# A change to a kernel

A Trainium2 kernel in Tile for eight cores. Each change is traced through the code before it is run; then its result is given, and at the end why.

## The inputs

From the reference program:

~~~python
D_MODEL = 1024
BATCH = 1
SEQ = 2048
DEPTH = 1
N_MEM = 256
MIX_WIDTH = D_MODEL
CONV_WIDTH = MIX_WIDTH // 2
CONV_GROUPS = 8
CONV_K = 3
GLA_HEADS = 4
GLA_DV = (MIX_WIDTH - CONV_WIDTH) // GLA_HEADS
GLA_DK = GLA_DV // 2
GLA_K_TOTAL = GLA_HEADS * GLA_DK
GLA_V_TOTAL = GLA_HEADS * GLA_DV
GLA_LOWRANK = 16
GLA_GATE_NORM = 16.0
GLA_CHUNK = 64
XA_HEADS = 4
XA_HEAD_DIM = D_MODEL // XA_HEADS
D_FF = 4 * D_MODEL
EPS = 1e-6
SPLITS = [CONV_WIDTH, CONV_WIDTH, CONV_WIDTH,
          GLA_K_TOTAL, GLA_K_TOTAL, GLA_V_TOTAL, GLA_V_TOTAL,
          GLA_LOWRANK, GLA_LOWRANK]
W_IN_COLS = int(sum(SPLITS))
kernel_name = "hybrid_conv_gla_memxattn_encoder_block"
_drawn_inputs = setup_float32
def setup_float32(seed: int = 0) -> dict:
    key = jax.random.key(0)
    ks = jax.random.split(key, 24)
    L, D = DEPTH, D_MODEL
    nrm = lambda k, shape, fan_in: jax.random.normal(k, shape, jnp.float32) * (fan_in ** -0.5)
    gain = lambda k, shape: 1.0 + 0.01 * jax.random.normal(k, shape, jnp.float32)
    bias = lambda k, shape: 0.1 * jax.random.normal(k, shape, jnp.float32)
    return {
        "x": jax.random.normal(ks[0], (BATCH, SEQ, D), jnp.float32),
        "mem": jax.random.normal(ks[1], (BATCH, N_MEM, D), jnp.float32),
        "mix_norm": gain(ks[2], (L, D)),
        "w_in": nrm(ks[3], (L, D, W_IN_COLS), D),
        "conv_w": nrm(ks[4], (L, CONV_K, CONV_WIDTH), CONV_K),
        "conv_norm": gain(ks[5], (L, CONV_WIDTH)),
        "w_af": nrm(ks[6], (L, GLA_LOWRANK, GLA_K_TOTAL), GLA_LOWRANK),
        "b_af": bias(ks[7], (L, GLA_K_TOTAL)),
        "w_ab": nrm(ks[8], (L, GLA_LOWRANK, GLA_K_TOTAL), GLA_LOWRANK),
        "b_ab": bias(ks[9], (L, GLA_K_TOTAL)),
        "gla_norm": gain(ks[10], (L, GLA_DV)),
        "w_out": nrm(ks[11], (L, MIX_WIDTH, D), MIX_WIDTH),
        "xa_norm": gain(ks[12], (L, D)),
        "mem_norm": gain(ks[13], (L, D)),
        "w_xq": nrm(ks[14], (L, D, D), D),
        "w_xkv": nrm(ks[15], (L, D, 2 * D), D),
        "w_xo": nrm(ks[16], (L, D, D), D),
        "mlp_norm": gain(ks[17], (L, D)),
        "w_up": nrm(ks[18], (L, D, D_FF), D),
        "w_down": nrm(ks[19], (L, D_FF, D), D_FF),
        "final_norm": gain(ks[20], (D,)),
    }
def setup_float32(seed=0):
    import zlib
    import numpy as np
    out = dict(_drawn_inputs(seed))
    spreads = {}
    factors = {'mix_norm': 4.293,
     'conv_norm': 8.0,
     'b_af': 5.133,
     'b_ab': 4.993,
     'gla_norm': 8.0,
     'xa_norm': 8.0,
     'mem_norm': 8.0,
     'mlp_norm': 7.247,
     'final_norm': 5.925}
    for name, (base, spread) in spreads.items():
        noise = np.random.default_rng([zlib.crc32(name.encode()), seed]).standard_normal(out[name].shape)
        drawn = base * np.exp(spread * noise) if base else spread * noise
        out[name] = __import__('jax').numpy.asarray(drawn.astype(out[name].dtype))
    for name, factor in factors.items():
        out[name] = (out[name] * factor).astype(out[name].dtype)
    return out
def setup_inputs():
    return {k: jnp.asarray(v).astype(jnp.bfloat16) for k, v in setup_float32(0).items()}
~~~

## The kernel

This version passes the check below.

~~~python
import numpy as np
import concourse.bass as bass
import concourse.tile as tile
from concourse import mybir
BF = mybir.dt.bfloat16
F32 = mybir.dt.float32
FH = mybir.dt.float16
AF = mybir.ActivationFunctionType
OP = mybir.AluOpType
AX = mybir.AxisListType
EPS = 1e-6
T = 256
GROUPS = [list(range(8))]
def input_shard_spec():
    return {}
def bcast(ap, n):
    return ap.unsqueeze(len(ap.shape)).to_broadcast(list(ap.shape) + [n])
def kernel(tc, ins, outs):
    nc = tc.nc
    V, S, G, PE = nc.vector, nc.scalar, nc.gpsimd, nc.tensor
    out = outs[0] if isinstance(outs, (list, tuple)) else outs
    pid = nc.partition_id()
    import ml_dtypes
    bf = ml_dtypes.bfloat16
    ident_np = np.eye(128, dtype=bf)
    ones_np = np.ones((128, 128), dtype=bf)
    blk_np = np.kron(np.eye(2), np.ones((64, 64))).astype(bf)
    cb_np = np.concatenate([ident_np, ones_np, blk_np], axis=1)
    sidx = np.arange(128)[:, None]
    cidx = np.arange(128)[None, :]
    mask_np = np.tile((sidx <= cidx).astype(np.uint16), (1, 4))
    rst = np.ones((128, 512), np.float32)
    rst[:, ::128] = 0.0
    rst8 = np.ones((128, 32), np.float32)
    rst8[:, ::8] = 0.0
    cf_np = np.concatenate([rst, rst8], axis=1)
    pm = np.zeros((8, 128, 36), np.float32)
    for r in range(8):
        for j in range(8):
            pm[r, :, 0 + j] = j < r
            pm[r, :, 8 + j] = j < r
            pm[r, :, 16 + j] = j > r
            pm[r, :, 24 + j] = j > r
        pm[r, 0, 32] = r > 0
        pm[r, 1, 32] = r < 7
    t_id = nc.inline_tensor(np.eye(128, dtype=np.float16), name="cid")
    t_cb = nc.inline_tensor(cb_np, name="cbk")
    t_mask = nc.inline_tensor(mask_np, name="cmask")
    t_cf = nc.inline_tensor(cf_np, name="cfk")
    t_pm = nc.inline_tensor(pm, name="cpm")
    x = ins["x"][0]
    mem = ins["mem"][0]
    W = {k: ins[k][0].rearrange("(k p) n -> p k n", p=128)
         for k in ("w_in", "w_out", "w_xq", "w_xkv", "w_xo", "w_up", "w_down")}
    from contextlib import ExitStack
    with ExitStack() as es:
        cst = es.enter_context(tc.tile_pool(name="cst", bufs=1))
        wp = es.enter_context(tc.tile_pool(name="wp", bufs=8))
        big = es.enter_context(tc.tile_pool(name="big", bufs=1))
        wk = es.enter_context(tc.tile_pool(name="wk", bufs=2))
        ps = es.enter_context(tc.tile_pool(name="ps", bufs=8, space=bass.MemoryType.PSUM))
        def psum(shape, dt=F32, name="bank"):
            return ps.tile(shape, dt, tag="bank", name=name)
        xt = big.tile([128, 2, 1024], BF, tag="k4", bufs=8, name="xt")
        xh = big.tile([2, 1024], BF, name="xh")
        for b in range(2):
            nc.sync.dma_start(out=xt[:, b, :], in_=x[bass.ds(pid * 256 + b * 128, 128), :])
        xv = x.rearrange("(r t) d -> r t d", r=8)
        cbk = cst.tile([128, 384], BF, name="cbk")
        S.dma_start(out=cbk[:], in_=t_cb[:])
        idh = cst.tile([128, 128], FH, name="idh")
        S.dma_start(out=idh[:], in_=t_id[:])
        ident, ones, blk1 = cbk[:, 0:128], cbk[:, 128:256], cbk[:, 256:384]
        gb = cst.tile([128, 64], BF, name="gb")
        gf = cst.tile([128, 64], F32, name="gf")
        def colvec(ap1d):
            return ap1d.rearrange("(k p) -> p k", p=128)
        def small(eng, off, n, src):
            with nc.allow_non_contiguous_dma(reason="small parameter vectors"):
                eng.dma_start(out=gb[:, off:off + n], in_=src)
        small(S, 0, 8, colvec(ins["mix_norm"][0]))
        pmt = cst.tile([128, 36], F32, name="pmt")
        G.dma_start(out=xh[0:1, :], in_=xv[bass.ds((pid + 7) % 8, 1), 255, :])
        G.dma_start(out=xh[1:2, :], in_=xv[bass.ds((pid + 1) % 8, 1), 0, :])
        G.dma_start(out=pmt[:], in_=t_pm[bass.ds(pid, 1), :, :].rearrange("a p f -> (a p) f"))
        def wchunk(key, k0, k1, c0, c1, eng=nc.sync):
            n = (k1 - k0) * (c1 - c0)
            t = wp.tile([128, n], BF, tag="w", name="w_" + key)
            v = t[:].rearrange("p (k n) -> p k n", k=k1 - k0)
            eng.dma_start(out=v, in_=W[key][:, k0:k1, c0:c1])
            return v
        wlr = cst.tile([128, 8, 32], BF, name="wlr")
        nc.sync.dma_start(out=wlr[:], in_=W["w_in"][:, :, 3072:3104])
        w_qk = wchunk("w_in", 0, 8, 1536, 2048)
        w_v = wchunk("w_in", 0, 8, 2048, 2560)
        wab = cst.tile([32, 512], BF, name="wab")
        V.memset(wab[:], 0.0)
        S.dma_start(out=wab[0:16, 0:256], in_=ins["w_af"][0])
        S.dma_start(out=wab[16:32, 256:512], in_=ins["w_ab"][0])
        small(S, 8, 2, colvec(ins["b_af"][0]))
        small(S, 10, 2, colvec(ins["b_ab"][0]))
        cfk = cst.tile([128, 544], F32, name="cfk")
        G.dma_start(out=cfk[:], in_=t_cf[:])
        maskt = cst.tile([128, 512], mybir.dt.uint16, name="maskt")
        G.dma_start(out=maskt[:], in_=t_mask[:])
        memt = big.tile([128, 2, 1024], BF, tag="k4", bufs=8, name="memt")
        nc.sync.dma_start(out=memt[:], in_=mem.rearrange("(b p) d -> p b d", p=128))
        wkv = cst.tile([128, 8, 256], BF, name="wkv")
        nc.sync.dma_start(out=wkv[:, :, 0:128], in_=W["w_xkv"][:, :, bass.ds(pid * 128, 128)])
        nc.sync.dma_start(out=wkv[:, :, 128:256], in_=W["w_xkv"][:, :, bass.ds(pid * 128 + 1024, 128)])
        small(G, 12, 8, colvec(ins["mem_norm"][0]))
        small(G, 20, 4, colvec(ins["conv_w"][0, 0]))
        small(G, 24, 4, colvec(ins["conv_w"][0, 1]))
        small(G, 28, 4, colvec(ins["conv_w"][0, 2]))
        small(G, 32, 4, colvec(ins["conv_norm"][0]))
        small(G, 36, 1, colvec(ins["gla_norm"][0]))
        small(G, 37, 8, colvec(ins["xa_norm"][0]))
        small(G, 45, 8, colvec(ins["mlp_norm"][0]))
        gfin = cst.tile([128, 1024], BF, name="gfin")
        G.dma_start(out=gfin[:], in_=ins["final_norm"][:].unsqueeze(0).to_broadcast([128, 1024]))
        w_cc = wchunk("w_in", 0, 8, 512, 1024)
        w_cu = wchunk("w_in", 0, 8, 1024, 1536)
        w_cb = wchunk("w_in", 0, 8, 0, 512)
        w_g = wchunk("w_in", 0, 8, 2560, 3072)
        w_o = [wchunk("w_out", 0, 4, 0, 1024), wchunk("w_out", 4, 8, 0, 1024)]
        w_q2 = [wchunk("w_xq", 0, 8, 512 * i, 512 * i + 512) for i in range(2)]
        w_xo = [wchunk("w_xo", 0, 8, 512 * i, 512 * i + 512) for i in range(2)]
        w_up = [wchunk("w_up", 0, 8, 512 * i, 512 * i + 512) for i in range(8)]
        w_dn = [wchunk("w_down", 4 * i, 4 * i + 4, 0, 1024) for i in range(8)]
        V.tensor_copy(gf[:, 0:12], gb[:, 0:12])
        V.tensor_copy(gf[:, 12:53], gb[:, 12:53])
        g_mix, g_mem, g_conv, g_gla = gf[:, 0:8], gf[:, 12:20], gf[:, 32:36], gf[:, 36:37]
        g_xa, g_mlp = gf[:, 37:45], gf[:, 45:53]
        epst = cst.tile([128, 1], F32, name="epst")
        V.memset(epst[:], EPS)
        def rms_scaled(dst, xap, n, width, mask=None):
            junk = wk.tile([128, 1024], BF, tag="w2k", name="junk", bufs=6)
            ss = wk.tile([128, 1], F32, tag="ss", name="ss")
            S.activation(junk[:n, :width], xap, AF.Square, accum_out=ss[:n])
            S.activation(ss[:n], ss[:n], AF.Ln, scale=1.0 / width, bias=epst[:n])
            r = wk.tile([128, 1], F32, tag="ssr", name="ssr")
            S.activation(r[:n], ss[:n], AF.Exp, scale=-0.5)
            if mask is None:
                V.tensor_scalar(dst, xap, r[:n], None, OP.mult)
            else:
                V.tensor_scalar(dst, xap, r[:n], mask, OP.mult, OP.mult)
        hT = big.tile([128, 8, 258], FH, tag="k4", bufs=8, name="hT")
        def norm_T(xap, dst, g):
            xs = wk.tile([128, 1024], FH, tag="w2k", name="xs", bufs=6)
            rms_scaled(xs[:], xap, 128, 1024)
            p = psum([128, 8, 128], FH)
            for k in range(8):
                PE.transpose(p[:, k, :], xs[:, k * 128:k * 128 + 128], idh[:])
            for h in range(2):
                hs = slice(h * 4, h * 4 + 4)
                V.tensor_tensor(dst[:, hs, :], p[:, hs, :], bcast(g[:, hs], 128), OP.mult)
        for b in range(2):
            norm_T(xt[:, b, :], hT[:, :, 1 + b * 128:129 + b * 128], g_mix)
        xhs = big.tile([2, 1024], FH, name="xhs")
        rms_scaled(xhs[:], xh[:], 2, 1024, mask=pmt[0:2, 32:33])
        p = psum([128, 8, 2], FH)
        for k in range(8):
            PE.transpose(p[:, k, :], xhs[:, k * 128:k * 128 + 128], idh[0:2, 0:2])
        V.tensor_tensor(hT[:, :, 0:258:257], p[:], bcast(g_mix, 2), OP.mult)
        def proj(p_ap, w, c0, n, rhs, nk=8):
            for k in range(nk):
                PE.matmul(p_ap, lhsT=w[:, k, c0:c0 + n], rhs=rhs(k), start=(k == 0), stop=(k == nk - 1))
        own = lambda k: hT[:, k, 1:257]
        plr = psum([32, 256])
        proj(plr[:], wlr, 0, 32, own)
        lr = big.tile([32, 256], BF, name="lr")
        S.copy(lr[:], plr[:])
        gwork = big.tile([128, 16, 256], F32, tag="k16a", name="gwork")
        la = gwork[:, 0:4, :]
        mn = gwork[:, 4:8, :]
        for dd in range(2):
            pz = psum([128, 2, 256])
            for t in range(2):
                PE.matmul(pz[:, t, :], lhsT=wab[:, dd * 256 + t * 128:dd * 256 + t * 128 + 128], rhs=lr[:], start=True, stop=True)
            for t in range(2):
                i = dd * 2 + t
                bias = gf[:, 8 + i:9 + i]
                S.activation(la[:, i, :], pz[:, t, :], AF.Abs, bias=bias)
                V.tensor_scalar(mn[:, i, :], pz[:, t, :], bias, 0.0, OP.add, OP.min)
            sl = slice(dd * 2, dd * 2 + 2)
            S.activation(la[:, sl, :], la[:, sl, :], AF.Exp, scale=-1.0)
            S.activation(la[:, sl, :], la[:, sl, :], AF.Ln, bias=1.0)
            V.tensor_tensor(la[:, sl, :], mn[:, sl, :], la[:, sl, :], OP.subtract)
        pk = psum([128, 2, 256])
        for t in range(2):
            proj(pk[:, t, :], w_qk, 256 + t * 128, 128, own)
        kT = big.tile([128, 2, 256], FH, name="kT")
        S.copy(kT[:], pk[:])
        vt = big.tile([128, 2, 512], FH, name="vt")
        for b in range(2):
            pv = psum([128, 512])
            for k in range(8):
                PE.matmul(pv[:], lhsT=hT[:, k, 1 + b * 128:129 + b * 128], rhs=w_v[:, k, :], start=(k == 0), stop=(k == 7))
            S.copy(vt[:, b, :], pv[:])
        pre = gwork[:, 8:12, :]
        pc = gwork[:, 12:16, :]
        for dd in range(2):
            sl = slice(dd * 2, dd * 2 + 2)
            f2 = lambda t_: t_[:, sl, :].rearrange("p a b -> p (a b)")
            V.tensor_tensor_scan(f2(pre), cfk[:, 0:512], f2(la), 0.0, OP.mult, OP.add)
        pre4 = pre[:].rearrange("p i (b t) -> p (i b) t", b=2)
        pc4 = pc[:].rearrange("p i (b t) -> p (i b) t", b=2)
        la4 = la[:].rearrange("p i (b t) -> p (i b) t", b=2)
        bcm = lambda sl: pre4[:, sl, 63:64].to_broadcast([128, 4, 128])
        V.tensor_tensor(pc4[:, 0:4, :], pre4[:, 0:4, :], bcm(slice(0, 4)), OP.subtract)
        V.tensor_tensor(la4[:, 4:8, :], pre4[:, 4:8, :], la4[:, 4:8, :], OP.subtract)
        V.tensor_tensor(pc4[:, 4:8, :], la4[:, 4:8, :], bcm(slice(4, 8)), OP.subtract)
        ek = big.tile([128, 4, 256], F32, tag="k4", bufs=8, name="ek")
        eq = big.tile([128, 4, 256], F32, tag="k4", bufs=8, name="eq")
        s16 = 1.0 / 16.0
        S.activation(ek[:, 0:2, :], pc[:, 0:2, :], AF.Exp, scale=-s16)
        S.activation(ek[:, 2:4, :], pc[:, 2:4, :], AF.Exp, scale=s16)
        a1 = cst.tile([128, 8], F32, name="a1")
        a2 = cst.tile([128, 8], F32, name="a2")
        dcy = cst.tile([128, 8], F32, name="dcy")
        tmp8 = cst.tile([128, 8], F32, name="tmp8")
        V.tensor_tensor(tmp8[:].unsqueeze(2), pre4[:, :, 127:128], pre4[:, :, 63:64], OP.subtract)
        S.activation(a1[:].unsqueeze(2), pre4[:, :, 63:64], AF.Exp, scale=s16)
        S.activation(a2[:], tmp8[:], AF.Exp, scale=s16)
        V.tensor_tensor(dcy[:], a1[:], a2[:], OP.mult)
        kd = big.tile([128, 4, 256], BF, name="kd")
        for dd in range(2):
            sl = slice(dd * 2, dd * 2 + 2)
            V.tensor_tensor(kd[:, sl, :], kT[:], ek[:, sl, :], OP.mult)
        pq = psum([128, 2, 256])
        for t in range(2):
            proj(pq[:, t, :], w_qk, t * 128, 128, own)
        qT = big.tile([128, 2, 256], FH, name="qT")
        S.activation(qT[:], pq[:], AF.Copy, scale=0.125)
        kdt = big.tile([128, 8, 128], BF, name="kdt")
        pkt = psum([128, 8, 128], BF)
        kd8 = kd[:].rearrange("p i (b t) -> p (i b) t", b=2)
        for i in range(8):
            PE.transpose(pkt[:, i, :], kd8[:, i, :], ident)
        S.copy(kdt[:, 0:4, :], pkt[:, 0:4, :])
        V.tensor_copy(kdt[:, 4:8, :], pkt[:, 4:8, :])
        U = big.tile([128, 8, 128], F32, tag="k4", bufs=8, name="U")
        payf = big.tile([128, 264], F32, name="pay")
        pay = payf[:, 0:256].bitcast(BF)
        logd = payf[:, 256:264]
        for dd in range(2):
            pu = psum([128, 4, 128])
            for j in range(4):
                i = dd * 4 + j
                t, b = j // 2, j % 2
                for e in range(2):
                    h = t * 2 + e
                    PE.matmul(pu[e * 64:e * 64 + 64, j, :], lhsT=kdt[:, i, e * 64:e * 64 + 64],
                              rhs=vt[:, b, h * 128:h * 128 + 128], start=True, stop=True)
            usc = a2 if dd == 0 else a1
            V.tensor_tensor(U[:, dd * 4:dd * 4 + 4, :], pu[:], bcast(usc[:, dd * 4:dd * 4 + 4], 128), OP.mult)
        for dd in range(2):
            for t in range(2):
                i0 = dd * 4 + t * 2
                near, far = (i0, i0 + 1) if dd == 0 else (i0 + 1, i0)
                o = (dd * 2 + t) * 128
                V.scalar_tensor_tensor(pay[:, o:o + 128], U[:, near, :], dcy[:, far:far + 1], U[:, far, :], OP.mult, OP.add)
        V.tensor_tensor(logd[:, 0:4].unsqueeze(2), pre4[:, 0:8:2, 127:128], pre4[:, 1:8:2, 127:128], OP.add)
        V.memset(logd[:, 4:8], 0.0)
        rallf = big.tile([128, 8, 264], F32, tag="k8a", name="rall")
        rall = rallf[:].bitcast(BF)
        with tc.collective(replica_groups=GROUPS, shared_outs=[rallf[:]], sems=1) as cc:
            (recv,) = cc.sems
            inc = cc.remote_dma_broadcast_einops(rallf[:], payf[:], remote_sem=recv, repeat="R p f -> S p R f")
            cc.wait_inc(recv, inc, acquire=[rallf[:]])
        S.activation(eq[:, 0:2, :], pc[:, 0:2, :], AF.Exp, scale=s16)
        S.activation(eq[:, 2:4, :], pc[:, 2:4, :], AF.Exp, scale=-s16)
        qd = big.tile([128, 4, 256], BF, name="qd")
        for dd in range(2):
            sl = slice(dd * 2, dd * 2 + 2)
            V.tensor_tensor(qd[:, sl, :], qT[:], eq[:, sl, :], OP.mult)
        mT = big.tile([128, 8, 256], FH, tag="k4", bufs=8, name="mT")
        for b in range(2):
            norm_T(memt[:, b, :], mT[:, :, b * 128:b * 128 + 128], g_mem)
        kv = big.tile([128, 512], FH, name="kv")
        pkm = psum([128, 512])
        proj(pkm[:, 0:256], wkv, 0, 128, lambda k: mT[:, k, :])
        for b in range(2):
            for k in range(8):
                PE.matmul(pkm[:, 256 + b * 128:384 + b * 128], lhsT=mT[:, k, b * 128:b * 128 + 128], rhs=wkv[:, k, 128:256],
                          start=(k == 0), stop=(k == 7))
        S.copy(kv[:], pkm[:])
        kva = big.tile([128, 8, 512], FH, tag="k8b", name="kva")
        with tc.collective(replica_groups=GROUPS, shared_outs=[kva[:]], sems=1) as cc:
            (recv,) = cc.sems
            inc = cc.remote_dma_broadcast_einops(kva[:], kv[:], remote_sem=recv, repeat="R p f -> S p R f")
            cc.wait_inc(recv, inc, acquire=[kva[:]])
        yT = big.tile([128, 8, 256], FH, tag="k4", bufs=8, name="yT")
        full = lambda k: hT[:, k, :]
        for h in range(2):
            yc = wk.tile([128, 2, 256], F32, tag="w2k", name="yc", bufs=6)
            for t2 in range(2):
                t = h * 2 + t2
                pcu = psum([128, 258])
                proj(pcu[:], w_cu, t * 128, 128, full)
                cu = wk.tile([128, 258], FH, tag="w1k", name="cu", bufs=8)
                S.copy(cu[:], pcu[:])
                pcc = psum([128, 258])
                proj(pcc[:], w_cc, t * 128, 128, full)
                hp = wk.tile([128, 258], F32, tag="w1k", name="hp", bufs=8)
                V.tensor_tensor(hp[:], pcc[:], cu[:], OP.mult)
                acc = wk.tile([128, 256], F32, tag="w1k", name="acc", bufs=8)
                V.tensor_scalar(acc[:], hp[:, 0:256], gf[:, 20 + t:21 + t], None, OP.mult)
                V.scalar_tensor_tensor(acc[:], hp[:, 1:257], gf[:, 24 + t:25 + t], acc[:], OP.mult, OP.add)
                V.scalar_tensor_tensor(acc[:], hp[:, 2:258], gf[:, 28 + t:29 + t], acc[:], OP.mult, OP.add)
                pcb = psum([128, 256])
                proj(pcb[:], w_cb, t * 128, 128, own)
                V.tensor_tensor(yc[:, t2, :], pcb[:], acc[:], OP.mult)
            sq = wk.tile([128, 2, 256], BF, tag="w1k", name="sq", bufs=8)
            S.activation(sq[:], yc[:], AF.Square)
            pss = psum([128, 512])
            PE.matmul(pss[:], lhsT=blk1, rhs=sq[:].rearrange("p a b -> p (a b)"), start=True, stop=True)
            l = wk.tile([128, 2, 256], F32, tag="w2k", name="rl", bufs=6)
            lf = l[:].rearrange("p a b -> p (a b)")
            S.activation(lf, pss[:], AF.Ln, scale=1.0 / 64, bias=epst[:])
            S.activation(lf, lf, AF.Exp, scale=-0.5)
            for t2 in range(2):
                t = h * 2 + t2
                V.scalar_tensor_tensor(yT[:, t, :], yc[:, t2, :], g_conv[:, t:t + 1], l[:, t2, :], OP.mult, OP.mult)
        sg = big.tile([128, 4, 256], FH, name="sg")
        for h in range(2):
            pg = psum([128, 2, 256])
            for t2 in range(2):
                proj(pg[:, t2, :], w_g, (h * 2 + t2) * 128, 128, own)
            S.activation(sg[:, h * 2:h * 2 + 2, :], pg[:], AF.Silu)
        V.tensor_scalar(sg[:], sg[:], g_gla, None, OP.mult)
        po = [psum([128, 2, 2, 128], name=f"po{e}") for e in range(2)]
        for e in range(2):
            sl = slice(e * 64, e * 64 + 64)
            for b in range(2):
                pa = psum([128, 2, 2, 128])
                for dd in range(2):
                    for t in range(2):
                        PE.matmul(pa[:, dd, t, :], lhsT=kd8[sl, dd * 4 + t * 2 + b, :],
                                  rhs=qd[sl, dd * 2 + t, b * 128:b * 128 + 128], start=True, stop=True)
                at = wk.tile([128, 2, 128], FH, tag="w1k", name="at", bufs=8)
                S.copy(at[:], pa[:, 1, :, :])
                V.copy_predicated(at[:].rearrange("p a b -> p (a b)"), maskt[:, 0:256], pa[:, 0, :, :].rearrange("p a b -> p (a b)"))
                for t in range(2):
                    h = t * 2 + e
                    first = b == 0 and t == 0
                    PE.matmul(po[e][:, t, b, :], lhsT=vt[:, b, h * 128:h * 128 + 128], rhs=at[:, t, :],
                              start=first, stop=False, skip_group_check=not first)
        wgt = cst.tile([128, 32], F32, name="wgt")
        lall = cst.tile([128, 32], F32, name="lall")
        incl = cst.tile([128, 32], F32, name="incl")
        ld = rallf[:, :, 256:260]
        lall3 = lall[:].rearrange("p (i j) -> p i j", j=8)
        incl3 = incl[:].rearrange("p (i j) -> p i j", j=8)
        pm3 = pmt[:, 0:32].rearrange("p (i j) -> p i j", j=8)
        V.tensor_tensor(lall3, ld.rearrange("p j i -> p i j"), pm3, OP.mult)
        V.tensor_tensor_scan(incl[:], cfk[:, 512:544], lall[:], 0.0, OP.mult, OP.add)
        V.tensor_tensor(lall3[:, 0:2, :], incl3[:, 0:2, 7:8].to_broadcast([128, 2, 8]), incl3[:, 0:2, :], OP.subtract)
        V.tensor_tensor(lall3[:, 2:4, :], incl3[:, 2:4, :], lall3[:, 2:4, :], OP.subtract)
        S.activation(wgt[:], lall[:], AF.Exp, scale=s16)
        V.tensor_tensor(wgt[:], wgt[:], pmt[:, 0:32], OP.mult)
        Sst = big.tile([128, 4, 128], F32, name="Sst")
        for i in range(4):
            js = range(0, 7) if i < 2 else range(1, 8)
            for n, j in enumerate(js):
                src = rall[:, j, i * 128:i * 128 + 128]
                w = wgt[:, i * 8 + j:i * 8 + j + 1]
                if n == 0:
                    V.tensor_scalar(Sst[:, i, :], src, w, None, OP.mult)
                else:
                    V.scalar_tensor_tensor(Sst[:, i, :], src, w, Sst[:, i, :], OP.mult, OP.add)
        Sb = big.tile([128, 8, 128], BF, name="Sb")
        for i in range(4):
            dd = i // 2
            ssc = a1 if dd == 0 else a2
            n0, n1 = (i * 2, i * 2 + 1) if dd == 0 else (i * 2 + 1, i * 2)
            S.activation(Sb[:, n0, :], Sst[:, i, :], AF.Copy, scale=ssc[:, n0:n0 + 1])
            V.scalar_tensor_tensor(Sst[:, i, :], Sst[:, i, :], dcy[:, n0:n0 + 1], U[:, n0, :], OP.mult, OP.add)
            S.activation(Sb[:, n1, :], Sst[:, i, :], AF.Copy, scale=ssc[:, n1:n1 + 1])
        for e in range(2):
            sl = slice(e * 64, e * 64 + 64)
            for b in range(2):
                for t in range(2):
                    for dd in range(2):
                        PE.matmul(po[e][:, t, b, :], lhsT=Sb[sl, dd * 4 + t * 2 + b, :],
                                  rhs=qd[sl, dd * 2 + t, b * 128:b * 128 + 128], start=False, stop=(dd == 1),
                                  skip_group_check=not (b == 0 and t == 0))
            sq = wk.tile([128, 512], BF, tag="w1k", name="sq", bufs=8)
            pof = po[e][:].rearrange("p t b c -> p (t b c)")
            S.activation(sq[:], pof, AF.Square)
            pss = psum([128, 512])
            PE.matmul(pss[:], lhsT=ones, rhs=sq[:], start=True, stop=True)
            l = wk.tile([128, 512], F32, tag="w2k", name="rl", bufs=6)
            S.activation(l[:], pss[:], AF.Ln, scale=1.0 / 128, bias=epst[:])
            S.activation(l[:], l[:], AF.Exp, scale=-0.5)
            on = wk.tile([128, 2, 256], FH, tag="w1k", name="on", bufs=8)
            V.tensor_tensor(on[:].rearrange("p a b -> p (a b)"), pof, l[:], OP.mult)
            V.tensor_tensor(yT[:, 4 + e:8:2, :], on[:], sg[:, e:4:2, :], OP.mult)
        xx = big.tile([128, 16, 256], F32, tag="k16b", name="xx")
        x1 = xx[:, 0:8, :]
        h2 = big.tile([128, 8, 256], BF, tag="k4", bufs=8, name="h2")
        sq1 = big.tile([128, 8, 256], BF, tag="k4", bufs=8, name="sq1")
        for b in range(2):
            bs = slice(b * 128, b * 128 + 128)
            for h in range(2):
                p = psum([128, 4, 128])
                for m in range(4):
                    mm = h * 4 + m
                    PE.matmul(p[:, m, :], lhsT=xt[:, b, mm * 128:mm * 128 + 128], rhs=ident, start=True, stop=False)
                    for k in range(8):
                        PE.matmul(p[:, m, :], lhsT=w_o[k // 4][:, k % 4, mm * 128:mm * 128 + 128], rhs=yT[:, k, bs],
                                  start=False, stop=(k == 7))
                hs = slice(h * 4, h * 4 + 4)
                V.tensor_tensor(h2[:, hs, bs], p[:], bcast(g_xa[:, hs], 128), OP.mult)
                S.copy(x1[:, hs, bs], p[:])
                S.activation(sq1[:, hs, bs], p[:], AF.Square)
        x2 = xx[:, 8:16, :]
        x2b = big.tile([128, 8, 256], BF, tag="k4", bufs=8, name="x2b")
        h3 = big.tile([128, 8, 256], BF, tag="k4", bufs=8, name="h3")
        sq2 = big.tile([128, 8, 256], BF, tag="k4", bufs=8, name="sq2")
        oT = big.tile([128, 8, 256], BF, tag="k4", bufs=8, name="oT")
        q2 = big.tile([128, 8, 256], BF, tag="k4", bufs=8, name="q2")
        x2t = big.tile([128, 2, 1024], BF, tag="k4", bufs=8, name="x2t")
        r2 = cst.tile([128, 2], F32, name="r2")
        for b in range(2):
            bs = slice(b * 128, b * 128 + 128)
            pst = psum([128, 2])
            for k in range(8):
                PE.matmul(pst[:, 0:1], lhsT=sq1[:, k, bs], rhs=ones[:, 0:1], start=(k == 0), stop=(k == 7))
            rq = wk.tile([128, 1], F32, tag="rq", name="rq")
            S.activation(rq[:], pst[:, 0:1], AF.Ln, scale=1.0 / 1024, bias=epst[:])
            S.activation(rq[:], rq[:], AF.Exp, scale=-0.5)
            V.tensor_scalar(rq[:], rq[:], 1.0 / 16, None, OP.mult)
            for h in range(2):
                p = psum([128, 4, 128])
                for m in range(4):
                    proj(p[:, m, :], w_q2[h], m * 128, 128, lambda k: h2[:, k, bs])
                S.copy(q2[:, h * 4:h * 4 + 4, bs], p[:])
            pr = wk.tile([128, 4, 256], BF, tag="w2k", name="pr", bufs=6)
            mx = wk.tile([128, 4], F32, tag="mx", name="mx")
            sm = wk.tile([128, 4], F32, tag="sm", name="sm")
            for h2_ in range(2):
                p = psum([128, 2, 256])
                for e in range(2):
                    h = h2_ * 2 + e
                    for t in range(2):
                        PE.matmul(p[:, e, :], lhsT=q2[:, h * 2 + t, bs], rhs=kva[:, h * 2 + t, 0:256], start=(t == 0), stop=(t == 1))
                V.tensor_reduce(mx[:, h2_ * 2:h2_ * 2 + 2], p[:], AX.X, OP.max)
                V.tensor_scalar(mx[:, h2_ * 2:h2_ * 2 + 2], mx[:, h2_ * 2:h2_ * 2 + 2], rq[:], -1.0, OP.mult, OP.mult)
                for e in range(2):
                    h = h2_ * 2 + e
                    S.activation(pr[:, h, :], p[:, e, :], AF.Exp, bias=mx[:, h:h + 1], scale=rq[:], accum_out=sm[:, h:h + 1])
            V.reciprocal(sm[:], sm[:])
            for h in range(4):
                V.tensor_scalar(pr[:, h, :], pr[:, h, :], sm[:, h:h + 1], None, OP.mult)
            ppt = psum([128, 8, 128], BF)
            for h in range(4):
                for mt in range(2):
                    PE.transpose(ppt[:, h * 2 + mt, :], pr[:, h, mt * 128:mt * 128 + 128], ident)
            prT = wk.tile([128, 8, 128], BF, tag="w2k", name="prT", bufs=6)
            S.copy(prT[:, 0:4, :], ppt[:, 0:4, :])
            V.tensor_copy(prT[:, 4:8, :], ppt[:, 4:8, :])
            for hh in range(2):
                p = psum([128, 4, 128])
                for m in range(4):
                    j = hh * 4 + m
                    for mt in range(2):
                        PE.matmul(p[:, m, :], lhsT=kva[:, j, 256 + mt * 128:384 + mt * 128], rhs=prT[:, (j // 2) * 2 + mt, :],
                                  start=(mt == 0), stop=(mt == 1))
                S.copy(oT[:, hh * 4:hh * 4 + 4, bs], p[:])
            for h in range(2):
                p = psum([128, 4, 128])
                for m in range(4):
                    proj(p[:, m, :], w_xo[h], m * 128, 128, lambda k: oT[:, k, bs])
                hs = slice(h * 4, h * 4 + 4)
                V.tensor_tensor(x2[:, hs, bs], p[:], x1[:, hs, bs], OP.add)
                V.tensor_tensor(h3[:, hs, bs], x2[:, hs, bs], bcast(g_mlp[:, hs], 128), OP.mult)
                S.copy(x2b[:, hs, bs], x2[:, hs, bs])
                S.activation(sq2[:, hs, bs], x2[:, hs, bs], AF.Square)
        actt = [big.tile([128, 16, 256], BF, tag="k8" + "ab"[i], name=f"act{i}") for i in range(2)]
        def up(c, m, bsl):
            n = len(range(*bsl.indices(256)))
            return n
        for c in range(8):
            for mp in range(2):
                p = psum([128, 2, 256])
                for m in range(2):
                    proj(p[:, m, :], w_up[c], (mp * 2 + m) * 128, 128, lambda k: h3[:, k, :])
                ru = wk.tile([128, 2, 256], BF, tag="w1k", name="ru", bufs=8)
                S.activation(ru[:], p[:], AF.Relu)
                j = c * 4 + mp * 2
                V.tensor_tensor(actt[j // 16][:, j % 16:j % 16 + 2, :], ru[:], ru[:], OP.mult)
            if c == 1:
                for b in range(2):
                    bs = slice(b * 128, b * 128 + 128)
                    pst = psum([128, 2])
                    for k in range(8):
                        PE.matmul(pst[:, 0:1], lhsT=sq2[:, k, bs], rhs=ones[:, 0:1], start=(k == 0), stop=(k == 7))
                    V.tensor_scalar(r2[:, b:b + 1], pst[:, 0:1], 1.0 / 1024, EPS, OP.mult, OP.add)
                    pt = psum([128, 8, 128], BF)
                    for k in range(8):
                        PE.transpose(pt[:, k, :], x2b[:, k, bs], ident)
                    S.copy(x2t[:, b, :], pt[:].rearrange("p a b -> p (a b)"))
                V.reciprocal(r2[:], r2[:])
        fin = big.tile([128, 2, 1024], BF, tag="k4", bufs=8, name="fin")
        gat = [big.tile([128, 8, 1024], BF, tag="k16" + "ab"[b], name=f"gat{b}") for b in range(2)]
        ov = out[0].rearrange("(r b p) d -> b p r d", r=8, b=2)
        for b in range(2):
            bs = slice(b * 128, b * 128 + 128)
            y = [wk.tile([128, 512], F32, tag="w2k", name=f"y{h}", bufs=6) for h in range(2)]
            ss = wk.tile([128, 2], F32, tag="fss", name="fss")
            for h in range(2):
                p = psum([128, 512])
                for k in range(32):
                    PE.matmul(p[:], lhsT=actt[k // 16][:, k % 16, bs], rhs=w_dn[k // 4][:, k % 4, h * 512:h * 512 + 512], start=(k == 0), stop=(k == 31))
                V.scalar_tensor_tensor(y[h][:], p[:], r2[:, b:b + 1], x2t[:, b, h * 512:h * 512 + 512], OP.mult, OP.add)
                jk = wk.tile([128, 512], BF, tag="w1k", name="jk", bufs=8)
                S.activation(jk[:], y[h][:], AF.Square, accum_out=ss[:, h:h + 1])
            rf = wk.tile([128, 1], F32, tag="rf", name="rf")
            V.tensor_tensor(rf[:], ss[:, 0:1], ss[:, 1:2], OP.add)
            S.activation(rf[:], rf[:], AF.Ln, scale=1.0 / 1024, bias=epst[:])
            S.activation(rf[:], rf[:], AF.Exp, scale=-0.5)
            for h in range(2):
                V.scalar_tensor_tensor(fin[:, b, h * 512:h * 512 + 512], y[h][:], rf[:], gfin[:, h * 512:h * 512 + 512], OP.mult, OP.mult)
            with tc.collective(replica_groups=GROUPS, shared_outs=[gat[b][:]], sems=1) as cc:
                (recv,) = cc.sems
                inc = cc.remote_dma_broadcast_einops(gat[b][:], fin[:, b, :], remote_sem=recv, repeat="R p f -> S p R f")
                cc.wait_inc(recv, inc, acquire=[gat[b][:]])
            nc.sync.dma_start(out=ov[b], in_=gat[b][:])
~~~

## The check

Each version is built for the chip and then run in the instruction-level simulator with its race detector on. The run must end, and the outputs must be finite and agree with the reference within bounds. A version can fail by a data race, a semaphore race, a deadlock, NaN or inf, wrong values, a read of memory that it has not written, or a refusal by the build. The simulator fills memory that was never written with NaN and refuses most reads of bytes that still belong to an earlier tile. Tile gives a tile its slot at its first write; tiles of one tag take their slots in the order in which the code first writes them, while other ready work may be reordered; a deadlock over slots is found when the kernel is built.

## Change 1, to the kernel above

~~~diff
--- before.py
+++ after.py
@@ -2,6 +2,7 @@
 import concourse.bass as bass
 import concourse.tile as tile
 from concourse import mybir
+from concourse.libnrt import PhysicalAddress, get_dma_mask_from_physical, logical_to_physical_core_id
 BF = mybir.dt.bfloat16
 F32 = mybir.dt.float32
 FH = mybir.dt.float16
@@ -10,6 +11,7 @@
 AX = mybir.AxisListType
 EPS = 1e-6
 T = 256
+NENG = 8
 GROUPS = [list(range(8))]
 def input_shard_spec():
     return {}
@@ -28,12 +30,7 @@
     cb_np = np.concatenate([ident_np, ones_np, blk_np], axis=1)
     sidx = np.arange(128)[:, None]
     cidx = np.arange(128)[None, :]
-    mask_np = np.tile((sidx <= cidx).astype(np.uint16), (1, 4))
-    rst = np.ones((128, 512), np.float32)
-    rst[:, ::128] = 0.0
-    rst8 = np.ones((128, 32), np.float32)
-    rst8[:, ::8] = 0.0
-    cf_np = np.concatenate([rst, rst8], axis=1)
+    mask_np = np.tile((sidx <= cidx).astype(np.uint16), (1, 2))
     pm = np.zeros((8, 128, 36), np.float32)
     for r in range(8):
         for j in range(8):
@@ -46,7 +43,6 @@
     t_id = nc.inline_tensor(np.eye(128, dtype=np.float16), name="cid")
     t_cb = nc.inline_tensor(cb_np, name="cbk")
     t_mask = nc.inline_tensor(mask_np, name="cmask")
-    t_cf = nc.inline_tensor(cf_np, name="cfk")
     t_pm = nc.inline_tensor(pm, name="cpm")
     x = ins["x"][0]
     mem = ins["mem"][0]
@@ -61,28 +57,39 @@
         ps = es.enter_context(tc.tile_pool(name="ps", bufs=8, space=bass.MemoryType.PSUM))
         def psum(shape, dt=F32, name="bank"):
             return ps.tile(shape, dt, tag="bank", name=name)
+        S.preload_act_table_set("natural_log_exp_and_others")
         xt = big.tile([128, 2, 1024], BF, tag="k4", bufs=8, name="xt")
         xh = big.tile([2, 1024], BF, name="xh")
         for b in range(2):
             nc.sync.dma_start(out=xt[:, b, :], in_=x[bass.ds(pid * 256 + b * 128, 128), :])
         xv = x.rearrange("(r t) d -> r t d", r=8)
+        idh = cst.tile([128, 128], FH, name="idh")
+        S.dma_start(out=idh[:], in_=t_id[:])
+        prow = cst.tile([12, 128], BF, name="prow")
+        prow2 = cst.tile([41, 128], BF, name="prow2")
+        def rows(ap1d):
+            return ap1d.rearrange("(k p) -> k p", p=128)
+        S.dma_start(out=prow[0:8, :], in_=rows(ins["mix_norm"][0]))
+        S.dma_start(out=prow[8:10, :], in_=rows(ins["b_af"][0]))
+        S.dma_start(out=prow[10:12, :], in_=rows(ins["b_ab"][0]))
         cbk = cst.tile([128, 384], BF, name="cbk")
         S.dma_start(out=cbk[:], in_=t_cb[:])
-        idh = cst.tile([128, 128], FH, name="idh")
-        S.dma_start(out=idh[:], in_=t_id[:])
         ident, ones, blk1 = cbk[:, 0:128], cbk[:, 128:256], cbk[:, 256:384]
-        gb = cst.tile([128, 64], BF, name="gb")
-        gf = cst.tile([128, 64], F32, name="gf")
-        def colvec(ap1d):
-            return ap1d.rearrange("(k p) -> p k", p=128)
-        def small(eng, off, n, src):
-            with nc.allow_non_contiguous_dma(reason="small parameter vectors"):
-                eng.dma_start(out=gb[:, off:off + n], in_=src)
-        small(S, 0, 8, colvec(ins["mix_norm"][0]))
+        wab = cst.tile([32, 512], BF, name="wab")
+        V.memset(wab[:], 0.0)
+        S.dma_start(out=wab[0:16, 0:256], in_=ins["w_af"][0])
+        S.dma_start(out=wab[16:32, 256:512], in_=ins["w_ab"][0])
         pmt = cst.tile([128, 36], F32, name="pmt")
         G.dma_start(out=xh[0:1, :], in_=xv[bass.ds((pid + 7) % 8, 1), 255, :])
         G.dma_start(out=xh[1:2, :], in_=xv[bass.ds((pid + 1) % 8, 1), 0, :])
         G.dma_start(out=pmt[:], in_=t_pm[bass.ds(pid, 1), :, :].rearrange("a p f -> (a p) f"))
+        off = 0
+        for nm, n in (("mem_norm", 8), ("conv_w", 12), ("conv_norm", 4), ("gla_norm", 1), ("xa_norm", 8), ("mlp_norm", 8)):
+            src = ins[nm][0]
+            if nm == "conv_w":
+                src = src.rearrange("j d -> (j d)")
+            G.dma_start(out=prow2[off:off + n, :], in_=rows(src))
+            off += n
         def wchunk(key, k0, k1, c0, c1, eng=nc.sync):
             n = (k1 - k0) * (c1 - c0)
             t = wp.tile([128, n], BF, tag="w", name="w_" + key)
@@ -93,42 +100,35 @@
         nc.sync.dma_start(out=wlr[:], in_=W["w_in"][:, :, 3072:3104])
         w_qk = wchunk("w_in", 0, 8, 1536, 2048)
         w_v = wchunk("w_in", 0, 8, 2048, 2560)
-        wab = cst.tile([32, 512], BF, name="wab")
-        V.memset(wab[:], 0.0)
-        S.dma_start(out=wab[0:16, 0:256], in_=ins["w_af"][0])
-        S.dma_start(out=wab[16:32, 256:512], in_=ins["w_ab"][0])
-        small(S, 8, 2, colvec(ins["b_af"][0]))
-        small(S, 10, 2, colvec(ins["b_ab"][0]))
         cfk = cst.tile([128, 544], F32, name="cfk")
-        G.dma_start(out=cfk[:], in_=t_cf[:])
-        maskt = cst.tile([128, 512], mybir.dt.uint16, name="maskt")
+        V.memset(cfk[:], 1.0)
+        V.memset(cfk[:, 0:512:128], 0.0)
+        V.memset(cfk[:, 512:544:8], 0.0)
+        maskt = cst.tile([128, 256], mybir.dt.uint16, name="maskt")
         G.dma_start(out=maskt[:], in_=t_mask[:])
+        w_cc = wchunk("w_in", 0, 8, 512, 1024)
+        w_cu = wchunk("w_in", 0, 8, 1024, 1536)
         memt = big.tile([128, 2, 1024], BF, tag="k4", bufs=8, name="memt")
         nc.sync.dma_start(out=memt[:], in_=mem.rearrange("(b p) d -> p b d", p=128))
         wkv = cst.tile([128, 8, 256], BF, name="wkv")
         nc.sync.dma_start(out=wkv[:, :, 0:128], in_=W["w_xkv"][:, :, bass.ds(pid * 128, 128)])
         nc.sync.dma_start(out=wkv[:, :, 128:256], in_=W["w_xkv"][:, :, bass.ds(pid * 128 + 1024, 128)])
-        small(G, 12, 8, colvec(ins["mem_norm"][0]))
-        small(G, 20, 4, colvec(ins["conv_w"][0, 0]))
-        small(G, 24, 4, colvec(ins["conv_w"][0, 1]))
-        small(G, 28, 4, colvec(ins["conv_w"][0, 2]))
-        small(G, 32, 4, colvec(ins["conv_norm"][0]))
-        small(G, 36, 1, colvec(ins["gla_norm"][0]))
-        small(G, 37, 8, colvec(ins["xa_norm"][0]))
-        small(G, 45, 8, colvec(ins["mlp_norm"][0]))
-        gfin = cst.tile([128, 1024], BF, name="gfin")
-        G.dma_start(out=gfin[:], in_=ins["final_norm"][:].unsqueeze(0).to_broadcast([128, 1024]))
-        w_cc = wchunk("w_in", 0, 8, 512, 1024)
-        w_cu = wchunk("w_in", 0, 8, 1024, 1536)
         w_cb = wchunk("w_in", 0, 8, 0, 512)
         w_g = wchunk("w_in", 0, 8, 2560, 3072)
         w_o = [wchunk("w_out", 0, 4, 0, 1024), wchunk("w_out", 4, 8, 0, 1024)]
+        gfin = cst.tile([128, 1024], BF, name="gfin")
+        nc.sync.dma_start(out=gfin[:], in_=ins["final_norm"][:].unsqueeze(0).to_broadcast([128, 1024]))
         w_q2 = [wchunk("w_xq", 0, 8, 512 * i, 512 * i + 512) for i in range(2)]
         w_xo = [wchunk("w_xo", 0, 8, 512 * i, 512 * i + 512) for i in range(2)]
         w_up = [wchunk("w_up", 0, 8, 512 * i, 512 * i + 512) for i in range(8)]
         w_dn = [wchunk("w_down", 4 * i, 4 * i + 4, 0, 1024) for i in range(8)]
-        V.tensor_copy(gf[:, 0:12], gb[:, 0:12])
-        V.tensor_copy(gf[:, 12:53], gb[:, 12:53])
+        gf = cst.tile([128, 64], F32, name="gf")
+        pp = psum([128, 12], BF)
+        PE.transpose(pp[:], prow[:], ident[0:12, 0:12])
+        V.tensor_copy(gf[:, 0:12], pp[:])
+        pp = psum([128, 42], BF)
+        PE.transpose(pp[:, 0:41], prow2[:], ident[0:41, 0:41])
+        V.tensor_copy(gf[:, 12:53], pp[:, 0:41])
         g_mix, g_mem, g_conv, g_gla = gf[:, 0:8], gf[:, 12:20], gf[:, 32:36], gf[:, 36:37]
         g_xa, g_mlp = gf[:, 37:45], gf[:, 45:53]
         epst = cst.tile([128, 1], F32, name="epst")
@@ -505,6 +505,19 @@
         fin = big.tile([128, 2, 1024], BF, tag="k4", bufs=8, name="fin")
         gat = [big.tile([128, 8, 1024], BF, tag="k16" + "ab"[b], name=f"gat{b}") for b in range(2)]
         ov = out[0].rearrange("(r b p) d -> b p r d", r=8, b=2)
+        def gather(b):
+            with tc.collective(replica_groups=GROUPS, shared_outs=[gat[b][:]], sems=1) as cc:
+                (recv,) = cc.sems
+                for arm in tc.SwitchCoreId([mybir.EngineType.Pool], n=512):
+                    me = arm.logical % 8
+                    dst = logical_to_physical_core_id(arm.logical - me, arm.node_id_4, trn_type="TRN2")
+                    pa = PhysicalAddress.from_phys(dst)
+                    free = get_dma_mask_from_physical(arm.pa.phys, dst)
+                    eng = [e for e in range(16) if free >> e & 1][:NENG]
+                    assert len(eng) == NENG, (arm, free)
+                    cc.remote_dma(gat[b][:, me, :], fin[:, b, :], remote_sem=recv, pid=pa.pnc, routing_id=pa.rid,
+                                  dma_engine_mask=sum(1 << e for e in eng))
+                cc.wait_inc(recv, 8 * NENG, acquire=[gat[b][:]])
         for b in range(2):
             bs = slice(b * 128, b * 128 + 128)
             y = [wk.tile([128, 512], F32, tag="w2k", name=f"y{h}", bufs=6) for h in range(2)]
@@ -522,8 +535,5 @@
             S.activation(rf[:], rf[:], AF.Exp, scale=-0.5)
             for h in range(2):
                 V.scalar_tensor_tensor(fin[:, b, h * 512:h * 512 + 512], y[h][:], rf[:], gfin[:, h * 512:h * 512 + 512], OP.mult, OP.mult)
-            with tc.collective(replica_groups=GROUPS, shared_outs=[gat[b][:]], sems=1) as cc:
-                (recv,) = cc.sems
-                inc = cc.remote_dma_broadcast_einops(gat[b][:], fin[:, b, :], remote_sem=recv, repeat="R p f -> S p R f")
-                cc.wait_inc(recv, inc, acquire=[gat[b][:]])
+            gather(b)
             nc.sync.dma_start(out=ov[b], in_=gat[b][:])
~~~

### Trace

1. Hunks in order.
- Imports `PhysicalAddress`, `get_dma_mask_from_physical`, `logical_to_physical_core_id`; sets `NENG = 8`.
- `mask_np` halves to 256 columns; `t_cf` and its arrays go.
- `S.preload_act_table_set(...)` is added.
- `idh` moves up; `prow` [12,128] and `prow2` [41,128] replace `gb` and the `small` loads; `wab` moves up.
- `cfk` is built by three memsets.
- Sync-queue order changes: `w_cc` and `w_cu` come before `memt`; `gfin` moves from G to sync.
- `gf` comes from two PE transposes through tag "bank".
- The final broadcasts of `fin` into `gat[b]` become `gather(b)`, with explicit remote DMAs and a wait on `recv`.

2. Mask and constants. Is a column above 256 still read? The only use is `maskt[:, 0:256]`, and the source has 2*128 = 256 columns, so the load matches. For `cfk`, `V.memset(cfk[:], 1.0)` writes all 544 columns, then columns 0, 128, 256, 384 and 512, 520, 528, 536 become zero. These equal `rst[:, ::128]` and `rst8[:, ::8]`. The three overlapping writes are on V, and Tile tracks write-after-write between them. Closed.

3. Parameter rows. Does each `gf` column hold the same vector as before? `prow` rows 0-7 are mix_norm, 8-9 b_af, 10-11 b_ab; transposed they land in `gf[:, 0:12]`, where `bias = gf[:, 8 + i:9 + i]` reads them. In `prow2` the offsets are mem_norm 0-7, conv_w 8-19, conv_norm 20-23, gla_norm 24, xa_norm 25-32, mlp_norm 33-40. Adding 12 gives 12, 20, 32, 36, 37, 45, with the end at 53.
conv_w as `(j d)` gives row 4j+k, hence columns 20, 24 and 28 for taps 0, 1 and 2, as `gf[:, 20 + t]`, `24 + t`, `28 + t` require. All 12 and all 41 rows are written before the transposes.

4. Transposes. Operands are BF with a BF PSUM output, and the identities are `ident[0:12, 0:12]` and `ident[0:41, 0:41]`, sliced from `cbk`, which is loaded earlier in the code. Does the odd count of 41 damage anything? The Trainium skill says a 2-byte transpose writes pairs as 4-byte words and pairs a last lone slot with zero. Column 41 is inside the [128, 42] tile and is not read; the copy takes 0:41. Column 40 starts an aligned word, so it lands in place. V reads bf16 from PSUM, which is allowed, and writes F32 in SBUF. Each tile needs one bank; both are released after their copies and nothing earlier holds a bank. Closed.

5. Weight slots. Tag "w" has 8 slots. First-write order is w_qk, w_v, w_cc, w_cu, w_cb, w_g, w_o0, w_o1, which fills slots 0 to 7; the ninth is `w_q2[0]`, which needs a released slot. This is the order of the earlier code too. Could the moved `memt`, `wkv` or `gfin` now sit behind a blocked weight load? All three are issued before `w_q2`, so none waits for a slot. Tag "k4" still goes xt, memt, hT. `gfin` is written long before its last-stage reader. No hang here.

6. Space. `gb` (128 B) and half of `maskt` (512 B) go; `prow` and `prow2` take 256 B each. The sum is essentially unchanged. The preload names a set with exp and ln; the Silu pass still needs its own load, which the compiler back end places before it according to the Trainium skill.

7. The new gather: which core is the target? `me = arm.logical % 8`, and `dst = logical_to_physical_core_id(arm.logical - me, ...)`.
- arm 0: me 0, target logical 0.
- arm 1: me 1, target 1 - 1 = 0.
- arm 4: me 4, target 0.
- arm 7: me 7, target 0.
Arms of later groups, such as 13, have me 5 and target 8, the base of their own group. There is no loop over destinations inside the arm: one `cc.remote_dma(gat[b][:, me, :], fin[:, b, :], ...)` per core. So in the group `list(range(8))` all eight pieces go to core 0.

8. Bytes on core 0. Slots me = 0..7 of `gat[b]` are each written once with [128,1024] BF, so all of `gat[b]` is filled there. The mask holds exactly 8 engines by the assert. If each engine posts one increment, core 0 gets 8 from each of 8 senders, 64, which equals `8 * NENG`. The Trainium skill describes the semaphore as counting engines that finish, which fits this; the exact count made by `remote_dma` lies in unprinted code. On core 0 the wait can be met.

9. Who performs the wait? `cc.wait_inc(recv, 8 * NENG, acquire=[gat[b][:]])` is indented at the level of `for arm`, outside the arms, inside the `with`. No arm or `tc.If` guards it, so cores 1 to 7 execute it as well. What increments `recv` on core 5? The only writer named is `remote_sem=recv` of the remote DMAs, and from step 7 each raises it at `pa.pnc`, the base core. Core 5's own DMA raises core 0's copy. The count on core 5 is 0, and it waits for 64. The removed code raised it everywhere: `remote_dma_broadcast_einops` with "S p R f" delivered every sender's piece to every receiver, with `inc` matching.

10. Could something else release cores 1 to 7? `sems=1` gives one semaphore per collective, and the b = 1 collective has the same destination, base core only. The earlier collectives for `rallf` and `kva` have their own `recv` and their own waits for what they add. Nothing printed adds to `recv` on a non-base core, at b = 0 or b = 1. The store `nc.sync.dma_start(out=ov[b], in_=gat[b][:])` there depends on the acquire, so it does not start.

11. Would another fault come first? If the wait were somehow skipped on cores 1 to 7, their store would read `gat[b]` that nobody wrote there, but the wait stands in front of it. A slot collision of `gat[0]` with `gwork`, or of `gat[1]` with `xx`, is covered by the shared_outs declaration as before; how readiness is signalled to senders is in unprinted code. The `dma_engine_mask` assert depends on unprinted helper values, so a build refusal is possible but not indicated.

12. Weighing. The parameter, mask, scan-constant and queue changes hold. The gather sends only to the base core, yet every core waits for 64 increments. Seven of eight cores should stop at the first `cc.wait_inc` of `gather(0)` on every schedule. The forecast is a hang; a refusal by a collective check in the builder is the lesser alternative.

Verdict before the run: it deadlocks (chance of passing: 8 in 100).

### Result

The version deadlocked.

~~~text
concourse.bass_interp.DeadlockException: Deadlock detected!
 Core 3 deadlocked waiting for Sem103 (collective_2_88), sem=0 is_ge 64 in instruction I-7716
 Core 3 deadlocked waiting for Sem97 (barrier_Pool_Activation_PE_DVE_SP_release), sem=0 is_ge 1 in instruction I-5577
 C
~~~

## Trying a fix

Steps 7 and 9 found this fault. Core 3 sits at sem=0 against is_ge 64 on collective_2_88, because `arm.logical - me` aims every send at the base core; the Pool barrier line is likely a consequence. The message is cut after "C". A repair must supply 8 senders times 8 engines on each core, since each core stores `ov[b]`.

~~~diff
--- before.py
+++ after.py
@@ -511,11 +511,12 @@
                 for arm in tc.SwitchCoreId([mybir.EngineType.Pool], n=512):
                     me = arm.logical % 8
-                    dst = logical_to_physical_core_id(arm.logical - me, arm.node_id_4, trn_type="TRN2")
-                    pa = PhysicalAddress.from_phys(dst)
-                    free = get_dma_mask_from_physical(arm.pa.phys, dst)
-                    eng = [e for e in range(16) if free >> e & 1][:NENG]
-                    assert len(eng) == NENG, (arm, free)
-                    cc.remote_dma(gat[b][:, me, :], fin[:, b, :], remote_sem=recv, pid=pa.pnc, routing_id=pa.rid,
-                                  dma_engine_mask=sum(1 << e for e in eng))
+                    for r in range(8):
+                        dst = logical_to_physical_core_id(arm.logical - me + r, arm.node_id_4, trn_type="TRN2")
+                        pa = PhysicalAddress.from_phys(dst)
+                        free = get_dma_mask_from_physical(arm.pa.phys, dst)
+                        eng = [e for e in range(16) if free >> e & 1][:NENG]
+                        assert len(eng) == NENG, (arm, free)
+                        cc.remote_dma(gat[b][:, me, :], fin[:, b, :], remote_sem=recv, pid=pa.pnc, routing_id=pa.rid,
+                                      dma_engine_mask=sum(1 << e for e in eng))
                 cc.wait_inc(recv, 8 * NENG, acquire=[gat[b][:]])
         for b in range(2):
~~~

Each core now sends its slice to all eight cores of its group, so every `gat[b]` is filled and every `recv` should reach 8 senders times 8 engines, 64, at b = 0 and b = 1. The new risks are the engine assert for pairs that were never tried, the number of sends in 512 arms, and whether the unprinted readiness signals cover eight destinations. The old broadcast had the same pattern, which favours a pass. Chance of passing: 64 in 100.

The patched version passed the check.

The run confirms that eight sends per core and `b` meet the count of 64 on all cores; no chip run was made. The patch cures the hang but gives up the narrowing to one receiver: 64 sends replace 8 for each `b`. "A repair must supply 8 senders times 8 engines on each core" is too strong: by the code, keeping the wait and the store to the arm with `me` 0 would also remove the unmet count. Cores 1 to 7 would then store nothing, and no printed line shows whether the check accepts that.

## Why change 1 failed

A count announced with `wait_inc` has to be raised on the announcing core itself. The declaration executes nothing; the store that reads the acquired `gat[b]` waits, and so does the kernel's end. Before the change the broadcast pushed to every receiver, so a wait and a store on every core were sound. A chip would hang as well: by the code, no sender targets the semaphores of cores 1 to 7.

The trace in hindsight. Steps 7 to 9 decided it: one destination, and a wait declared on all cores.

Step 12 is false in its place: "should stop at the first `cc.wait_inc` of `gather(0)`". `wait_inc` executes nothing by default; the store reading `gat[b]` holds, and the kernel's end waits for the announced count. Step 9's "cores 1 to 7 execute it as well" has the same fault: they announce it.

Step 8 left the increments per send to unprinted code; `is_ge 64` repeats the announced total and does not measure arrivals. The pass of the patched version bears out that eight senders meet it. Step 11's doubt about a build refusal is settled, since the simulator ran.

To carry over. When a broadcast is replaced by sends to a single core, check for every core that announces a count on the receive semaphore which sends raise that core's own copy, and whether its later reads of the acquired buffer belong only on the receiver.
